# A change to a kernel

A Trainium2 kernel in Tile. Each change is traced through the code before it is run; then its result is given, and at the end why.

## The inputs

From the reference program:

~~~python
D_MODEL = 1024
BATCH = 1
SEQ = 2048
DEPTH = 1
MEM_TOKENS = 256
ROPE_THETA = 10000.0
RMS_EPS = 1e-6
Q_BLOCK = 128
NEG_INF = -1e30
MLA_HEADS = 8
Q_LORA = 256
KV_LORA = 128
MLA_NOPE = 64
MLA_ROPE = 32
MLA_QK = MLA_NOPE + MLA_ROPE
MLA_V = 64
MLA_W = MLA_HEADS * MLA_V
DIFF_HEADS = 4
DIFF_D = 32
DIFF_V = 2 * DIFF_D
DIFF_W = DIFF_HEADS * DIFF_V
MEM_HEADS = 4
MEM_D = 64
MEM_W = MEM_HEADS * MEM_D
D_MIX = MLA_W + DIFF_W + MEM_W
IN_SPLITS = [
    Q_LORA,
    KV_LORA,
    MLA_ROPE,
    DIFF_HEADS * 2 * DIFF_D,
    DIFF_HEADS * 2 * DIFF_D,
    DIFF_W,
    MEM_W,
    D_MIX,
]
D_IN = int(sum(IN_SPLITS))
IN_OFFSETS = [int(v) for v in np.cumsum(IN_SPLITS)[:-1]]
kernel_name = "hymba_mla_diffattn_memory_block"
_drawn_inputs = setup_inputs
def setup_inputs(seed: int = 0) -> dict:
    key = jax.random.key(seed)
    ks = jax.random.split(key, 24)
    f32 = jnp.float32
    def nrm(k, shape, fan_in):
        return jax.random.normal(k, shape, f32) * (fan_in ** -0.5)
    def gain(k, shape):
        return 1.0 + 0.01 * jax.random.normal(k, shape, f32)
    x = jax.random.normal(ks[0], (BATCH, SEQ, D_MODEL), f32)
    mem = jax.random.normal(ks[1], (BATCH, MEM_TOKENS, D_MODEL), f32)
    offsets = jax.random.randint(ks[2], (BATCH, 1), 0, 4096, dtype=jnp.int32)
    positions = offsets + jnp.arange(SEQ, dtype=jnp.int32)[None, :]
    return {
        "x": x,
        "mem": mem,
        "positions": positions,
        "norm_g": gain(ks[3], (DEPTH, D_MODEL)),
        "w_in": nrm(ks[4], (DEPTH, D_MODEL, D_IN), D_MODEL),
        "mla_q_norm_g": gain(ks[5], (DEPTH, Q_LORA)),
        "mla_kv_norm_g": gain(ks[6], (DEPTH, KV_LORA)),
        "w_uq": nrm(ks[7], (DEPTH, Q_LORA, MLA_HEADS * MLA_QK), Q_LORA),
        "w_ukv": nrm(ks[8], (DEPTH, KV_LORA, MLA_HEADS * (MLA_NOPE + MLA_V)), KV_LORA),
        "mla_qn_g": gain(ks[9], (DEPTH, MLA_QK)),
        "mla_kn_g": gain(ks[10], (DEPTH, MLA_QK)),
        "diff_qn_g": gain(ks[11], (DEPTH, DIFF_D)),
        "diff_kn_g": gain(ks[12], (DEPTH, DIFF_D)),
        "diff_lambda": 0.1 * jax.random.normal(ks[13], (DEPTH, 4, DIFF_D), f32),
        "diff_subln_g": gain(ks[14], (DEPTH, DIFF_V)),
        "mem_norm_g": gain(ks[15], (DEPTH, D_MODEL)),
        "w_mem_kv": nrm(ks[16], (DEPTH, D_MODEL, 2 * MEM_W), D_MODEL),
        "mem_qn_g": gain(ks[17], (DEPTH, MEM_D)),
        "mem_kn_g": gain(ks[18], (DEPTH, MEM_D)),
        "w_out": nrm(ks[19], (DEPTH, D_MIX, D_MODEL), D_MIX),
    }
def setup_inputs(seed=0):
    import zlib
    import numpy as np
    out = dict(_drawn_inputs(seed))
    spreads = {}
    factors = {'norm_g': 8.0,
     'mla_q_norm_g': 8.0,
     'mla_kv_norm_g': 8.0,
     'mla_qn_g': 8.0,
     'mla_kn_g': 8.0,
     'diff_qn_g': 8.0,
     'diff_kn_g': 8.0,
     'diff_subln_g': 8.0,
     'mem_norm_g': 8.0,
     'mem_qn_g': 8.0,
     'mem_kn_g': 8.0}
    for name, (base, spread) in spreads.items():
        noise = np.random.default_rng([zlib.crc32(name.encode()), seed]).standard_normal(out[name].shape)
        drawn = base * np.exp(spread * noise) if base else spread * noise
        out[name] = __import__('jax').numpy.asarray(drawn.astype(out[name].dtype))
    for name, factor in factors.items():
        out[name] = (out[name] * factor).astype(out[name].dtype)
    return out
~~~

## The kernel

This version passes the check below. Parts that the changes do not touch are left out, as marked.

~~~python
import math
from contextlib import ExitStack
import numpy as np
import concourse.bass as bass
import concourse.tile as tile
from concourse import mybir
from concourse.masks import make_causal_mask, make_identity, make_lower_triangular
from concourse._compat import with_exitstack
F32 = mybir.dt.float32
F16 = mybir.dt.float16
BF16 = mybir.dt.bfloat16
I32 = mybir.dt.int32
AF = mybir.ActivationFunctionType
ALU = mybir.AluOpType
AX = mybir.AxisListType
P = 128
S = 2048
NT = S // P
NB = 4
DM = 1024
NK = DM // P
EPS = 1e-6
NEG = -1.0e30
WS = 64.0
MS = 32.0
LAM_INIT = 0.8 - 0.6 * math.exp(-0.3 * 0)
def _bc(ap, axis, n):
    ap = ap.unsqueeze(axis)
    shape = list(ap.shape)
    shape[axis] = n
    return ap.broadcast_to(shape)
@with_exitstack
def hybrid_block(ctx: ExitStack, tc: tile.TileContext, x, mem, positions, norm_g, w_in, mla_q_norm_g,
                 mla_kv_norm_g, w_uq, w_ukv, mla_qn_g, mla_kn_g, diff_qn_g, diff_kn_g, diff_lambda,
                 diff_subln_g, mem_norm_g, w_mem_kv, mem_qn_g, mem_kn_g, w_out, out):
    nc = tc.nc
    V, A, G, T, SP = nc.vector, nc.scalar, nc.gpsimd, nc.tensor, nc.sync
    cst = ctx.enter_context(tc.tile_pool(name="cst", bufs=1))
    big = ctx.enter_context(tc.tile_pool(name="big", bufs=22))
    kvp = ctx.enter_context(tc.tile_pool(name="kvp", bufs=5))
    wk = ctx.enter_context(tc.tile_pool(name="wk", bufs=1))
    sm = ctx.enter_context(tc.tile_pool(name="sm", bufs=2))
    dr = ctx.enter_context(tc.tile_pool(name="dr", bufs=1, space=bass.MemoryType.DRAM))
    ps_p = ctx.enter_context(tc.tile_pool(name="ps_p", bufs=2, space=bass.MemoryType.PSUM))
    ps_e = ctx.enter_context(tc.tile_pool(name="ps_e", bufs=3, space=bass.MemoryType.PSUM))
    ps_s = ctx.enter_context(tc.tile_pool(name="ps_s", bufs=2, space=bass.MemoryType.PSUM))
    ps_v = ctx.enter_context(tc.tile_pool(name="ps_v", bufs=1, space=bass.MemoryType.PSUM))
    def stack(shape, name):
        return wk.tile(shape, F16, tag="s2", name=name, bufs=6)
    def bigt(shape, name):
        return big.tile(shape, F16, tag="big", name=name)
    ident = cst.tile([P, P], BF16, name="ident")
    make_identity(nc, ident)
    mask_t = cst.tile([P, P], BF16, name="mask_t")
    make_lower_triangular(nc, mask_t, val=NEG, diag=False)
    mask_e = cst.tile([P, P], BF16, name="mask_e")
    make_causal_mask(nc, mask_e, mask_val=NEG)
    mhalf = cst.tile([P, 1], F32, name="mhalf")
    G.memset(mhalf, -0.5)
    halfpi = cst.tile([P, 1], F32, name="halfpi")
    G.memset(halfpi, math.pi / 2)
    def gain_cols(src, n, name, scale=None, eng=None):
        t = cst.tile([P, n], F32, name=name)
        (eng or SP).dma_start(t, src[0].rearrange("(k p) -> p k", p=P))
        if scale is not None:
            V.tensor_scalar_mul(t, t, scale)
        return t
    def gain_row(src, n, name):
        t = cst.tile([P, n], F32, name=name)
        SP.dma_start(t, src.broadcast_to([P, n]))
        return t
    gx = gain_cols(norm_g, NK, "gx", WS)
    gm = gain_cols(mem_norm_g, NK, "gm", WS, G)
    def rstd_of(ss, shape, name, tag="rstd", eps=EPS):
        r = sm.tile([P, 32 if tag == "rstd" else 8], F32, tag=tag, name=name)
        n = int(np.prod(shape))
        rv = r[:, 0:n]
        if len(shape) == 2:
            rv = rv.rearrange("p (a b) -> p a b", b=shape[1])
        G.tensor_scalar(rv, ss, eps, None, ALU.add)
        m = mhalf
        if len(shape) == 2:
            m = m.unsqueeze(2)
        G.tensor_tensor(rv, rv, m.broadcast_to([P] + list(shape)), ALU.pow)
        return rv
    def stage(name, pool=None):
        if pool is big:
            return big.tile([P, DM], F32, tag="big", name=name)
        if pool is kvp:
            return kvp.tile([P, DM], F32, tag="kT", name=name)
        return wk.tile([P, DM], F32, tag="f4", name=name, bufs=2)
    turned = []
    MPACE = 3
    PACE, NPACE = 6, 6
    def load(dst, src, pace=PACE):
        if 0 < len(turned) < 2 * NPACE:
            with tc.issue_after(turned[max(0, len(turned) - pace)].ins):
                SP.dma_start(dst, src)
        else:
            SP.dma_start(dst, src)
    def fetch_rows(src, name, pool=None, pace=PACE):
        xt = stage(f"xt_{name}", pool)
        load(xt, src, pace)
        return xt
    def turn(dst, src):
        for h in range(2):
            ps = ps_e.tile([P, 512], F32, tag="pe", name="pt")
            for k in range(4):
                T.matmul(ps[:, k * P:k * P + P], lhsT=src[:, (4 * h + k) * P:(4 * h + k + 1) * P], rhs=ident,
                         start=(k == 0), stop=(k == 3), skip_group_check=True)
            d = dst[:, 4 * h:4 * h + 4].rearrange("p k c -> p (k c)")
            last = V.tensor_copy(d, ps) if h else A.activation(d, ps, AF.Copy)
        return last
    def normed_t(xt, name, on_pe=False):
        hi = stack([P, DM], f"xh_{name}")
        ss = sm.tile([P, 1], F32, tag="ss1", name=f"ss_{name}")
        A.activation(hi, xt, AF.Square, scale=1.0 / math.sqrt(DM), accum_out=ss)
        r = rstd_of(ss, [1], f"r_{name}", "rstd_x")
        A.activation(hi, xt, AF.Copy, scale=r)
        ht = bigt([P, 2, NK, P], f"ht_{name}")
        turned.append(turn(ht[:, 0], hi) if on_pe else SP.dma_start_transpose(ht[:, 0], hi))
        lo = stack([P, DM], f"xl_{name}")
        V.scalar_tensor_tensor(lo, xt, r, hi, ALU.mult, ALU.subtract)
        turned.append(turn(ht[:, 1], lo) if on_pe else SP.dma_start_transpose(ht[:, 1], lo))
        return ht
    def load_w(w, cols, gains, name, out, pool=None, ahead=2, pace=PACE):
        n = sum(c for _, c in cols)
        kpu = 2 if n > 256 else 4
        def fetch(i):
            st = stage(f"wst_{name}{i}", pool).rearrange("p (k c) -> p k c", k=2)
            at = 0
            for c0, c in cols:
                load(st[:, :, at:at + c], w[0, 2 * i * P:(2 * i + 2) * P, c0:c0 + c].rearrange("(k p) c -> p k c", p=P), pace)
                at += c
            return st
        sts = [fetch(i) for i in range(ahead - 1)]
        yield 1.0
        for i in range(NK // 2):
            if i + ahead - 1 < NK // 2:
                sts.append(fetch(i + ahead - 1))
                yield 1.0
            st = sts[i]
            if 2 * i % kpu == 0:
                wt = bigt([P, kpu, 2, 1024 // kpu], f"w_{name}{i}")
            for k in range(2):
                g = gains[:, 2 * i + k:2 * i + k + 1]
                dst = wt[:, (2 * i + k) % kpu]
                A.activation(dst[:, 0, :n], st[:, k, :n], AF.Copy, scale=g)
                V.scalar_tensor_tensor(dst[:, 1, :n], st[:, k, :n], g, dst[:, 0, :n], ALU.mult, ALU.subtract)
                out.append(dst)
            yield 1.0
    def project(ps, ht, units, n):
        for k in range(NK):
            wt = units[k]
            T.matmul(ps[:, :n], lhsT=ht[:, 0, k], rhs=wt[:, 0, :n], start=(k == 0), stop=False)
            T.matmul(ps[:, :n], lhsT=ht[:, 0, k], rhs=wt[:, 1, :n], start=False, stop=False)
            T.matmul(ps[:, :n], lhsT=ht[:, 1, k], rhs=wt[:, 0, :n], start=False, stop=(k == NK - 1))
    def project_block(hts, units, n, dst):
        for t in range(4):
            ps = ps_p.tile([P, 512], F32, tag="pp", name="pp")
            project(ps, hts[t], units, n)
            A.activation(dst[:, t, 0:n], ps[:, :n], AF.Copy, scale=1.0 / WS)
            yield 0.01 * n
    def new_qkv(name):
        return wk.tile([P, 4, 256], F32, tag="qkv", name=name, bufs=2)
    def tmp4(name):
        return wk.tile([P, 1024], F32, tag="t4", name=name, bufs=2)
    top = tc.cur_priority
    tc.cur_priority = top + 1000
    g_mk = gain_row(mem_kn_g, 64, "g_mk")
    g_mq = gain_row(mem_qn_g, 64, "g_mq")
    V.tensor_tensor(g_mk, g_mk, g_mq, ALU.mult)
    mk = []
    mv = kvp.tile([P, 2, 4, 130], F16, tag="V", name="mv", bufs=5)
    mem_left = [0]
    def mem_kv():
        units = []
        xts = []
        for t in range(2):
            xts.append(fetch_rows(mem[0, t * P:(t + 1) * P, :], f"m{t}", big, MPACE))
            yield 1.0
        yield from load_w(w_mem_kv, [(0, 512)], gm, "mkv", units, kvp, pace=MPACE)
        hts = []
        for t in range(2):
            hts.append(normed_t(xts[t], f"m{t}"))
            yield 1.0
        kv = tmp4("mem_kv").rearrange("p (t c) -> p t c", t=2)
        for t in range(2):
            ps = ps_p.tile([P, 512], F32, tag="pp", name="pp")
            project(ps, hts[t], units, 512)
            A.activation(kv[:, t, :], ps, AF.Copy, scale=1.0 / WS)
            yield 5.0
        sq = tmp4("mem_sq")[:, 0:512].rearrange("p (t c) -> p t c", t=2)
        A.activation(sq, kv[:, 0:2, 0:256], AF.Square, scale=1.0 / 8.0)
        ss = sm.tile([P, 8], F32, tag="yss", name="mem_ss")
        V.reduce_sum(ss[:, 0:8], sq.rearrange("p t (h d) -> p (t h) d", d=64), axis=AX.X)
        r = rstd_of(ss[:, 0:8], [8], "mem_r", "rstd_x")
        kn = tmp4("mem_kn")[:, 0:512].rearrange("p (t h d) -> p t h d", t=2, d=64)
        rr = _bc(r.rearrange("p (t h) -> p t h", h=4), 3, 64)
        V.tensor_tensor(kn, kv[:, 0:2, 0:256].rearrange("p t (h d) -> p t h d", d=64), rr, ALU.mult)
        kn = kn.rearrange("p t h d -> p (t h) d")
        V.tensor_tensor(kn, kn, _bc(g_mk, 1, 8), ALU.mult)
        s1 = stack([P, 8, 2, 64], "mem_s1")
        s2 = stack([P, 8, 128], "mem_s2")
        A.activation(s1, _bc(kn, 2, 2), AF.Copy)
        V.tensor_tensor(s2[:, :, 0:64], kn, s1[:, :, 0, :], ALU.subtract)
        G.memset(s2[:, :, 64:128], MS)
        mk12 = kvp.tile([P, 2, 2, 4, P], F16, tag="kT", name="mk12")
        mk.extend([mk12[:, 0], mk12[:, 1]])
        SP.dma_start_transpose(mk[0].rearrange("p t h k -> p (t h) k"), s1.rearrange("p a b c -> p (a b c)"))
        SP.dma_start_transpose(mk[1].rearrange("p t h k -> p (t h) k"), s2.rearrange("p a c -> p (a c)"))
        vv = kv[:, 0:2, 256:512].rearrange("p t (h d) -> p t h d", d=64)
        A.activation(mv[:, :, :, 0:64], vv, AF.Copy)
        V.tensor_tensor(mv[:, :, :, 65:129], vv, mv[:, :, :, 0:64], ALU.subtract)
        G.memset(mv[:, :, :, 64:65], WS)
        mem_left.clear()
        yield 1.0
    cos_t = cst.tile([P, NT, 16], F32, name="cos_t")
    sin_t = cst.tile([P, NT, 16], F32, name="sin_t")
    def rope_tables():
        w1 = tmp4("rp1")
        w2 = tmp4("rp2")
        pos_i = w2[:, 768:784].bitcast(I32)
        SP.dma_start(pos_i, positions[0].rearrange("(t p) -> p t", p=P))
        pos_f = w2[:, 784:800]
        V.tensor_copy(pos_f, pos_i)
        inv = np.float32(10000.0) ** (-np.arange(0, 32, 2, dtype=np.float32) / np.float32(32))
        inv_t = w2[:, 800:816]
        for i in range(16):
            G.memset(inv_t[:, i:i + 1], float(inv[i]))
        ang = w1[:, 0:256]
        k = w1[:, 256:512]
        h = w1[:, 512:768]
        r = w1[:, 768:1024]
        a3 = ang.rearrange("p (t f) -> p t f", f=16)
        V.tensor_tensor(a3, _bc(pos_f, 2, 16), _bc(inv_t, 1, NT), ALU.mult)
        magic = 12582912.0
        V.tensor_scalar(k, ang, 1.0 / math.pi, magic, ALU.mult, ALU.add)
        V.tensor_scalar_sub(k, k, magic)
        p1 = 201.0 / 64.0
        p2 = math.pi - p1
        e2 = 2.0 ** (math.floor(math.log2(p2)) - 10)
        p2 = math.floor(p2 / e2) * e2
        p3 = math.pi - p1 - p2
        V.scalar_tensor_tensor(r, k, -p1, ang, ALU.mult, ALU.add)
        V.scalar_tensor_tensor(r, k, -p2, r, ALU.mult, ALU.add)
        V.scalar_tensor_tensor(r, k, -p3, r, ALU.mult, ALU.add)
        V.tensor_scalar(h, k, 0.5, -0.25, ALU.mult, ALU.add)
        V.tensor_scalar_add(h, h, magic)
        V.tensor_scalar_sub(h, h, magic)
        V.scalar_tensor_tensor(h, h, -2.0, k, ALU.mult, ALU.add)
        V.tensor_scalar(h, h, -2.0, 1.0, ALU.mult, ALU.add)
        V.scalar_tensor_tensor(w2[:, 0:256], r, -1.0, r, ALU.mult, ALU.max)
        A.activation(w2[:, 256:512], r, AF.Sin)
        A.activation(w2[:, 512:768], w2[:, 0:256], AF.Sin, scale=-1.0, bias=halfpi)
        V.tensor_tensor(sin_t.rearrange("p t f -> p (t f)"), w2[:, 256:512], h, ALU.mult)
        V.tensor_tensor(cos_t.rearrange("p t f -> p (t f)"), w2[:, 512:768], h, ALU.mult)
    g_dq = gain_row(diff_qn_g, 32, "g_dq")
    g_dk = gain_row(diff_kn_g, 32, "g_dk")
    g_q = gain_row(mla_qn_g, 96, "g_q")
    g_k = gain_row(mla_kn_g, 96, "g_k")
    g_n = cst.tile([P, 64], F32, name="g_n")
    V.tensor_tensor(g_n, g_q[:, 0:64], g_k[:, 0:64], ALU.mult)
    g_wo = cst.tile([P, 1], F32, name="g_wo")
    for i in range(2):
        SP.dma_start(g_wo[64 * i:64 * i + 64, :], diff_subln_g[0].rearrange("(p o) -> p o", o=1))
    V.tensor_scalar_mul(g_wo, g_wo, (1.0 - LAM_INIT) * WS)
    lamw = tmp4("lamw")
    lamt = lamw[:, 0:128].rearrange("p (a b) -> p a b", b=32)
    SP.dma_start(lamt.rearrange("p a b -> p (a b)"), diff_lambda.rearrange("o a b -> o (a b)").broadcast_to([P, 128]))
    lamp = lamw[:, 128:192].rearrange("p (a b) -> p a b", b=32)
    lams = cst.tile([P, 2], F32, name="lams")
    neglam = cst.tile([P, 1], F32, name="neglam")
    V.tensor_tensor(lamp, lamt[:, 0:4:2, :], lamt[:, 1:4:2, :], ALU.mult)
    V.reduce_sum(lams, lamp, axis=AX.X)
    A.activation(lams, lams, AF.Exp)
    V.tensor_tensor(neglam, lams[:, 1:2], lams[:, 0:1], ALU.subtract)
    V.tensor_scalar_sub(neglam, neglam, LAM_INIT)
    tc.cur_priority = top
    def rope_tabs(b, g, name):
        tb = wk.tile([P, 2, 4, 32], F32, tag="rtab", name=f"rt_{name}", bufs=1)
        c = cos_t[:, 4 * b:4 * b + 4, :]
        s = sin_t[:, 4 * b:4 * b + 4, :]
        g1, g2 = _bc(g[:, 0:16], 1, 4), _bc(g[:, 16:32], 1, 4)
        G.tensor_tensor(tb[:, 0, :, 0:16], c, g1, ALU.mult)
        G.tensor_tensor(tb[:, 0, :, 16:32], c, g2, ALU.mult)
        G.tensor_tensor(tb[:, 1, :, 0:16], s, g2, ALU.mult)
        G.tensor_tensor(tb[:, 1, :, 16:32], s, g1, ALU.mult)
        return tb
    def rope(dst, src, tb, nh, eng, name):
        tmp = tmp4(f"rtmp_{name}")[:, 0:128 * nh].rearrange("p (t h d) -> p t h d", t=4, d=32)
        C = _bc(tb[:, 0], 2, nh)
        Sn = _bc(tb[:, 1], 2, nh)
        eng.tensor_tensor(dst, src, C, ALU.mult)
        eng.tensor_tensor(tmp[..., 0:16], src[..., 16:32], Sn[..., 0:16], ALU.mult)
        eng.tensor_tensor(tmp[..., 16:32], src[..., 0:16], Sn[..., 16:32], ALU.mult)
        eng.tensor_tensor(dst[..., 0:16], dst[..., 0:16], tmp[..., 0:16], ALU.subtract)
        eng.tensor_tensor(dst[..., 16:32], dst[..., 16:32], tmp[..., 16:32], ALU.add)
    def rope_in_place(q, tb, nh, eng, tmp):
        tmp = tmp.rearrange("p (t h d) -> p t h d", t=4, d=32)
        C = _bc(tb[:, 0], 2, nh)
        Sn = _bc(tb[:, 1], 2, nh)
        eng.tensor_tensor(tmp[..., 0:16], q[..., 16:32], Sn[..., 0:16], ALU.mult)
        eng.tensor_tensor(tmp[..., 16:32], q[..., 0:16], Sn[..., 16:32], ALU.mult)
        eng.tensor_tensor(q, q, C, ALU.mult)
        eng.tensor_tensor(q[..., 0:16], q[..., 0:16], tmp[..., 0:16], ALU.subtract)
        eng.tensor_tensor(q[..., 16:32], q[..., 16:32], tmp[..., 16:32], ALU.add)
    zsc = dr.tile([3, P, NT, 2 * P], F32, name="zsc")
    part = dr.tile([P, NT, DM], F32, name="part")
    ysc = dr.tile([P, NB, 8, 1024], F16, name="ysc")
    hts = []
    def put_v(vt, ps):
        A.activation(vt[:, :, 0:64], ps, AF.Copy, scale=1.0 / WS)
        V.scalar_tensor_tensor(vt[:, :, 65:129], ps, 1.0 / WS, vt[:, :, 0:64], ALU.mult, ALU.subtract)
    def put_gate(z, ps):
        A.activation(z, ps, AF.Tanh, scale=0.5 / WS)
        V.scalar_tensor_tensor(z, z, 1.0, ps, ALU.add, ALU.mult)
    def new_qb(shape, name):
        return wk.tile(shape, F16, tag="qB", name=name, bufs=5)
    ready = set()
    EB = 1
    class Step:
        pass
    def est_block(st, i, nmap, mcol, lhs, rhs):
        b = st.b
        mx = sm.tile([P, nmap, 4, 2], F32, tag="mx", name=f"mx{i}_{st.name}", bufs=2)
        fold = b >= EB
        for m in range(nmap):
            for t in range(4):
                if fold and t % 2 == 0:
                    er = wk.tile([P, 2, 512], BF16, tag="er", name="er", bufs=1)
                for c in range(b + 1):
                    ps = ps_e.tile([P, 512], F32, tag="pe", name="pe")
                    n = (4 if c < b else t + 1) * P
                    T.matmul(ps[:, 0:n], lhsT=lhs(m, t), rhs=rhs(m, c, n // P), start=True, stop=c < b)
                    if c == b:
                        T.matmul(ps[:, t * P:n], lhsT=ident, rhs=mask_e, start=False, stop=True)
                    if not fold:
# ... lines 339 to 341 left out
                    else:
                        ec = wk.tile([P, 512], BF16, tag="ec", name="ec", bufs=4)
                        A.activation(ec[:, 0:n], ps[:, 0:n], AF.Copy)
                        V.tensor_tensor(er[:, t % 2, 0:n], er[:, t % 2, 0:n], ec[:, 0:n], ALU.max)
                    yield 0.5
                if fold and t % 2:
                    for n in (256, 128, 64):
                        V.tensor_tensor(er[:, :, 0:n], er[:, :, 0:n], er[:, :, n:2 * n], ALU.max)
                    V.reduce_max(mx[:, m, t - 1:t + 1, 0], er[:, :, 0:64], axis=AX.X)
        if b == 1 and not fold:
            mr = sm.tile([P, nmap * 4], F32, tag="mr", name=f"mr{i}_{st.name}", bufs=2)
# ... lines 353 to 358 left out
    def prep_d(st, units):
        g, b, nm = st.g, st.b, st.name
        qk = new_qkv(f"qkv_{nm}")[:, :, 0:256]
        vt = kvp.tile([P, 4, 2, 130], F16, tag="V", name=f"V_{nm}", bufs=5)
        st.z = wk.tile([P, 4, P], F32, tag="zt", name=f"zt_{nm}", bufs=3)
        G.memset(vt[:, :, :, 64:65], 1.0)
        for t in range(4):
            ps = ps_p.tile([P, 512], F32, tag="pp", name="pp")
# ... lines 367 to 371 left out
        sq = tmp4(f"sq_{nm}")
        A.activation(sq.rearrange("p (t c) -> p t c", t=4), qk, AF.Square, scale=1.0 / math.sqrt(32))
        yield 1.0
        ss = sm.tile([P, 32], F32, tag="ss", name=f"ss_{nm}")
# ... lines 376 to 386 left out
        kT = kvp.tile([P, 2, 4, 2, P], F16, tag="kT", name=f"kT_{nm}")
# ... lines 388 to 414 left out
        for i in range(2):
# ... lines 416 to 418 left out
            SP.dma_start_transpose(st.qB[i].rearrange("p t m k -> p (t m) k"), st.qs[i].rearrange("p t m r d -> p (t m r d)"))
            ready.add((st.name, i))
            yield 1.0
    class Map:
        def __init__(self, scale, scores, vtile, njt, diag0, unit, done):
            self.scale, self.scores, self.vtile, self.njt, self.diag0 = scale, scores, vtile, njt, diag0
            self.unit, self.done = unit, done
        def cost(self, j):
            return self.unit * (4 - max(0, j - self.diag0)) / 4
        def head(self, j):
            t0 = max(0, j - self.diag0)
            n = (4 - t0) * P
            ps = ps_s.tile([P, 512], F32, tag="st", name="st")
            self.scores(ps, j, t0, n, j >= self.diag0)
            p32 = wk.tile([P, 512], F32, tag="p32", name="p32", bufs=4)
            plo = wk.tile([P, 512], F16, tag="plo", name="plo", bufs=4)
            phi = p32.bitcast(BF16).rearrange("p (n t) -> p n t", t=2)[:, :, 1]
            A.activation(p32[:, :n], ps[:, :n], AF.Exp, scale=self.scale)
            V.tensor_tensor(plo[:, :n], p32[:, :n], phi[:, :n], ALU.subtract)
            return t0, phi, plo
        def tail(self, j, t0, phi, plo):
            if j == 0:
                self.pv = ps_v.tile([P, 4, P], F32, tag="pv", name="pv")
# ... lines 442 to 453 left out
            rl = sm.tile([P, 4], F32, tag="rl", name="rl", bufs=4)
# ... lines 455 to 457 left out
        def low(self, j, t0, plo):
            pvv, vt = self.pv, self.vtile(j)
            for t in range(t0, 4):
                c = slice((t - t0) * P, (t - t0 + 1) * P)
                last["pv"] = T.matmul(pvv[:, t, 0:65], lhsT=plo[:, c], rhs=vt[:, 0:65], start=False,
                                      stop=(j == self.njt - 1), skip_group_check=True)
    def new_ys(ct, b):
        return wk.tile([P, 2, 4, P], F16, tag="ys", name=f"ys{ct}_{b}", bufs=1)
    def finish(st, y, ct, ys, keep=False):
# ... lines 467 to 470 left out
        yt = wk.tile([P, 2, 4, P], F16, tag="yt", name=f"yt{ct}_{b}", bufs=1)
# ... lines 472 to 474 left out
        else:
            SP.dma_start(ysc[:, b, ct, :], yt.rearrange("p h t k -> p (h t k)"))
            stored.add((b, ct))
        yield 1.0
    last = {}
    stored = set()
    def await_y(b, cs):
        while any((b, c) not in stored for c in cs):
            yield 0.5
    def maps_d(st):
        b = st.b
        y = wk.tile([P, 4, 2, 64], F32, tag="y", name=f"y_{st.name}", bufs=2)
        maps = []
        for m in range(4):
            h = m // 2
            def scores(ps, j, t0, n, diag, m=m, h=h):
                T.matmul(ps[:, :n], lhsT=st.kTs[j // 4][0:97, h, j % 4, m % 2, :], rhs=st.qB[h][0:97, t0:4, m % 2, :],
                         start=True, stop=not diag)
                if diag:
                    T.matmul(ps[:, 0:P], lhsT=ident, rhs=mask_t, start=False, stop=True)
            def done(o, rl, m=m, h=h):
                if m % 2 == 0:
                    V.tensor_tensor(y[:, :, h, :], o, _bc(rl, 2, 64), ALU.mult)
                    return None
                V.tensor_scalar_mul(rl, rl, neglam)
                for t in range(4):
                    V.scalar_tensor_tensor(y[:, t, h, :], o[:, t, :], rl[:, t:t + 1], y[:, t, h, :], ALU.mult, ALU.add)
                return post_d(st, y) if m == 3 else None
            maps.append(Map(1.0 / math.sqrt(32), scores, lambda j, h=h: st.Vs[j // 4][:, j % 4, h, :], 4 * b + 4, 4 * b,
                            0.6, done))
        return maps
    def post_d(st, y):
        y8 = y.rearrange("p t h d -> p (t h) d")
        ss = sm.tile([P, 8], F32, tag="yss", name=f"yss_{st.name}")
# ... lines 509 to 522 left out
    def prep_m(st, units):
        b, nm = st.b, st.name
        qkv = new_qkv(f"qkv_{nm}")[:, :, 0:256]
        for t in range(4):
            ps = ps_p.tile([P, 512], F32, tag="pp", name="pp")
            project(ps, hts[4 * b + t], units, 512)
            A.activation(qkv[:, t], ps[:, 0:256], AF.Copy, scale=1.0 / WS)
            zt = wk.tile([P, 256], F32, tag="zc", name=f"zc2{b}{t}", bufs=2)
# ... lines 531 to 535 left out
        A.activation(sq, qkv, AF.Square, scale=1.0 / 8.0)
        yield 1.0
        ss = sm.tile([P, 32], F32, tag="ss", name=f"ss_{nm}")
# ... lines 539 to 547 left out
        st.qA = kvp.tile([P, 2, 4, 2, P], F16, tag="kT", name=f"qA_{nm}")
# ... lines 549 to 558 left out
    def est_m(st):
# ... lines 560 to 564 left out
        mx = sm.tile([P, 2, 4, 2], F32, tag="mx", name=f"mx_{nm}", bufs=2)
        for i in range(2):
            for t in range(4):
                ps = ps_e.tile([P, 512], F32, tag="pe", name="pe")
# ... lines 569 to 575 left out
            SP.dma_start_transpose(st.qB[i].rearrange("p t m k -> p (t m) k"), qm.rearrange("p t m r d -> p (t m r d)"))
            ready.add((nm, i))
            yield 0.5
    def maps_m(st):
# ... lines 580 to 582 left out
        for i in range(2):
            z = wk.tile([P, 4, P], F32, tag="zt", name=f"zt_{st.name}{i}", bufs=3)
            SP.dma_start(z, zsc[2, :, 4 * st.b:4 * st.b + 4, P * i:P * i + P])
            st.z.append(z)
        for h in range(4):
            def scores(ps, j, t0, n, diag, h=h):
                T.matmul(ps, lhsT=mk[0][:, j, h, :], rhs=st.qA[:, h // 2, :, h % 2, :], start=True, stop=False)
                T.matmul(ps, lhsT=mk[1][:, j, h, :], rhs=st.qB[h // 2][:, :, h % 2, :], start=False, stop=True)
            def done(o, rl, h=h):
                hp, i = h // 2, h % 2
                if i == 0:
                    ys[hp] = wk.tile([P, 4, 2, 64], F32, tag="y", name=f"y_{st.name}{hp}", bufs=2)
                V.tensor_tensor(ys[hp][:, :, i, :], o, _bc(rl, 2, 64), ALU.mult)
                return post_y(st, ys[hp], st.z[hp], 6 + hp) if i else None
            maps.append(Map(1.0 / 8.0, scores, lambda j, h=h: mv[:, j, h, :], 2, 2, 0.8, done))
        return maps
    def post_y(st, y, z, ct):
        yf = y.rearrange("p t h d -> p t (h d)")
        V.tensor_tensor(yf, yf, z, ALU.mult)
        yield 1.0
        yield from finish(st, yf, ct, new_ys(ct, st.b), keep=st.name == steps[-1].name)
    def gates(b, chunk, units):
        for t in range(4):
            ps = ps_p.tile([P, 512], F32, tag="pp", name="pp")
            project(ps, hts[4 * b + t], units, 256)
            zt = wk.tile([P, 256], F32, tag="zc", name=f"zc{chunk}{b}{t}", bufs=2)
            A.activation(zt, ps[:, 0:256], AF.Tanh, scale=0.5 / WS)
            V.scalar_tensor_tensor(zt, zt, 1.0, ps[:, 0:256], ALU.add, ALU.mult)
            SP.dma_start(zsc[chunk, :, 4 * b + t, :], zt)
            yield 2.6
# ... lines 613 to 615 left out
    lkv_d = dr.tile([P, NB, 1024], F16, name="lkv_d")
    lq_d = dr.tile([P, NB, 2048], F16, name="lq_d")
    def f16_tmp(name):
        return tmp4(name).bitcast(F16)
    def kv_latents():
        units = []
        yield from load_w(w_in, [(256, 160)], gx, "lk", units)
        for b in range(NB):
            kl = new_qkv(f"kl{b}")[:, :, 0:160]
            yield from project_block(hts[4 * b:4 * b + 4], units, 160, kl)
            sq = tmp4(f"lsk{b}")[:, 0:640].rearrange("p (t c) -> p t c", t=4)
            A.activation(sq[:, :, 0:128], kl[:, :, 0:128], AF.Square, scale=1.0 / math.sqrt(128))
            A.activation(sq[:, :, 128:160], kl[:, :, 128:160], AF.Square, scale=1.0 / math.sqrt(96))
            yield 1.0
            ss = sm.tile([P, 4], F32, tag="ssl", name=f"sslk{b}")
            sk = cst.tile([P, 4], F32, name=f"sskr{b}")
# ... lines 632 to 636 left out
            kr = cst.tile([P, 4, 32], F32, name=f"krot{b}")
# ... lines 638 to 652 left out
    def q_latents():
        units = []
        yield from load_w(w_in, [(0, 256)], gx, "lq", units)
        for b in range(NB):
# ... lines 657 to 661 left out
            ss = sm.tile([P, 4], F32, tag="ssl", name=f"sslq{b}")
# ... lines 663 to 680 left out
    def load_a_weights():
# ... lines 682 to 694 left out
        for src, rows, n, gains, dst, name in ((w_uq, 2, 768, gq, wuq, "uq"), (w_ukv, 1, 1024, gkv, wukv, "ukv")):
            for c in range(rows):
                f = wk.tile([P, 1024], F32, tag="f4", name=f"f_{name}{c}", bufs=2)
# ... lines 698 to 712 left out
    AB = [int(c) for c in str(13)]
    def new_v(b, nm):
        if b in AB:
            return bigt([P, 4, 2, 130], f"V_{nm}")
        return kvp.tile([P, 4, 2, 130], F16, tag="V", name=f"V_{nm}", bufs=5)
    def prep_a(st):
# ... lines 719 to 725 left out
        for t in range(4):
            ps = ps_p.tile([P, 512], F32, tag="pp", name="pp")
# ... lines 728 to 743 left out
        ss = sm.tile([P, 2, 8], F32, tag="ssa", name=f"ss_{nm}")
        for i, m in enumerate((sqt, knt)):
            sk = m[:, 768:1024].rearrange("p (t h d) -> p t h d", t=2, d=64)
            A.activation(sk, kn[:, 2 * i:2 * i + 2, :, 0:64], AF.Square, scale=1.0 / math.sqrt(96))
            V.reduce_sum(ss[:, 1, 4 * i:4 * i + 4], sk.rearrange("p t h d -> p (t h) d"), axis=AX.X)
        A.activation(sq, q, AF.Square, scale=1.0 / math.sqrt(96))
        yield 1.0
        V.reduce_sum(ss[:, 0, :], sq.rearrange("p t h d -> p (t h) d"), axis=AX.X)
        V.tensor_tensor(kn[..., 0:64], kn[..., 0:64], _bc(_bc(g_n, 1, 2), 1, 4), ALU.mult)
        yield 1.0
        s4 = ss[:, 1, :].rearrange("p (t h) -> p t h", h=2)
        G.tensor_tensor(s4, s4, _bc(ss_kr[b], 2, 2), ALU.add)
        r = rstd_of(ss.rearrange("p a b -> p (a b)"), [16], f"r_{nm}")
        rq = r[:, 0:8].rearrange("p (t h) -> p t h", h=2)
# ... lines 758 to 769 left out
        kT = bigt([P, 2, 4, 2, P], f"kT_{nm}") if b in AB else kvp.tile([P, 2, 4, 2, P], F16, tag="kT", name=f"kT_{nm}")
# ... lines 771 to 790 left out
        for h in range(2):
            yield from est_block(st, h, 1, lambda m: st.qs[h][:, 0, :, 96], lambda m, t: st.qB[h][0:96, 0, t, :],
                                 lambda m, c, n: st.kTs[c][0:96, h, 0:n, 0, :])
            SP.dma_start_transpose(st.qB[h][:, 0], st.qs[h][:, 0].rearrange("p t d -> p (t d)"))
            ready.add((nm, h))
            yield 1.0
    def maps_a(st):
# ... lines 798 to 800 left out
        st.z = wk.tile([P, 4, P], F32, tag="zt", name=f"zt_{st.name}", bufs=3)
        SP.dma_start(st.z, zsc[g // 2, :, 4 * b:4 * b + 4, P * (g % 2):P * (g % 2) + P])
        y = wk.tile([P, 4, 2, 64], F32, tag="y", name=f"y_{st.name}", bufs=2)
        maps = []
        for h in range(2):
            def scores(ps, j, t0, n, diag, h=h):
                kt = st.kTs[j // 4]
                q = st.qB[h]
                T.matmul(ps[:, :n], lhsT=kt[0:97, h, j % 4, 0, :], rhs=q[0:97, 0, t0:4, :], start=True, stop=False)
                T.matmul(ps[:, :n], lhsT=kt[0:96, h, j % 4, 0, :], rhs=q[0:96, 1, t0:4, :], start=False, stop=False)
                T.matmul(ps[:, :n], lhsT=kt[0:96, h, j % 4, 1, :], rhs=q[0:96, 0, t0:4, :], start=False, stop=not diag)
                if diag:
                    T.matmul(ps[:, 0:P], lhsT=ident, rhs=mask_t, start=False, stop=True)
            def done(o, rl, h=h):
                V.tensor_tensor(y[:, :, h, :], o, _bc(rl, 2, 64), ALU.mult)
                return post_y(st, y, st.z, st.g) if h else None
            maps.append(Map(1.0 / math.sqrt(96), scores, lambda j, h=h: st.Vs[j // 4][:, j % 4, h, :], 4 * b + 4, 4 * b,
                            1.0, done))
        return maps
    wout = {}
    def load_wout(cs):
        for c in cs:
            f = wk.tile([P, 1024], F32, tag="f4", name=f"f_wo{c}", bufs=2)
            SP.dma_start(f, w_out[0, c * P:(c + 1) * P, :])
            yield 1.0
            wt = bigt([P, 2, 1024], f"wo{c}")
            s = g_wo if c in (4, 5) else WS
            A.activation(wt[:, 0, :], f, AF.Copy, scale=s)
            V.scalar_tensor_tensor(wt[:, 1, :], f, s, wt[:, 0, :], ALU.mult, ALU.subtract)
            wout[c] = wt
            yield 1.0
    def y_pair(b, c):
        yt = bigt([P, 2, 2, 512], f"yl{b}{c}")
        SP.dma_start(yt.rearrange("p c h k -> p (c h k)"), ysc[:, b, c:c + 2, :].rearrange("p c n -> p (c n)"))
        return yt
    def out_tile(yt, t, hf, acc):
        ps = ps_p.tile([P, 512], F32, tag="pp", name="pp")
        tk = slice(P * t, P * t + P)
        o = slice(512 * hf, 512 * hf + 512)
        n = len(yt)
        for i, (c, y) in enumerate(yt):
            T.matmul(ps, lhsT=y[:, 0, tk], rhs=wout[c][:, 0, o], start=(i == 0), stop=False)
            T.matmul(ps, lhsT=y[:, 0, tk], rhs=wout[c][:, 1, o], start=False, stop=False)
            T.matmul(ps, lhsT=y[:, 1, tk], rhs=wout[c][:, 0, o], start=False, stop=(i == n - 1))
        V.scalar_tensor_tensor(acc, ps, 0.5 / WS, acc, ALU.mult, ALU.add)
    def out_dm():
        yield from load_wout(range(4, 8))
        for b in range(NB):
            yield from await_y(b, range(4, 8))
            yts = [y_pair(b, 4), y_pair(b, 6)]
            yt = [(4 + i, yts[i // 2][:, i % 2]) for i in range(4)]
            for t in range(4):
                i = 4 * b + t
                xr = wk.tile([P, DM], F32, tag="f4", name=f"xr{i}", bufs=2)
                SP.dma_start(xr, x[0, P * i:P * i + P, :])
                yield 0.5
                for hf in range(2):
                    out_tile(yt, t, hf, xr[:, 512 * hf:512 * hf + 512])
                    yield 2.6
                SP.dma_start(part[:, i, :], xr)
        yield from load_wout(range(0, 4))
    def out_a(b):
        yield from await_y(b, range(0, 4))
        yts = [y_pair(b, 0), y_pair(b, 2)]
        yt = [(i, yts[i // 2][:, i % 2]) for i in range(4)]
        for t in range(4):
            i = 4 * b + t
            xr = wk.tile([P, DM], F32, tag="f4", name=f"xa{i}", bufs=2)
            SP.dma_start(xr, part[:, i, :])
            yield 0.5
            for hf in range(2):
                out_tile(yt, t, hf, xr[:, 512 * hf:512 * hf + 512])
                yield 2.6
            SP.dma_start(out[0, P * i:P * i + P, :], xr)
    HELD = 4
    def out_last():
        b = NB - 1
        yield from await_y(b, range(0, 3))
        y01 = y_pair(b, 0)
        y2 = bigt([P, 2, 2, 512], "yl_last")
        SP.dma_start(y2[:, 0].rearrange("p h k -> p (h k)"), ysc[:, b, 2, :])
        last["acc"] = []
        yt = [(0, y01[:, 0]), (1, y01[:, 1]), (2, y2[:, 0])]
        for t in range(4):
            acc = big.tile([P, DM], F32, tag="big", name=f"acc{t}")
            last["acc"].append(acc)
            SP.dma_start(acc, part[:, 4 * b + t, :])
            yield 0.5
            for hf in range(2):
                if 2 * t + hf < 8 - HELD:
                    out_tile(yt, t, hf, acc[:, 512 * hf:512 * hf + 512])
                    yield 2.0
        last["yt"] = yt
    def out_tail():
        b = NB - 1
        with tc.issue_after(last["pv"].ins):
            for k in range(8 - HELD, 8):
                t, hf = k // 2, k % 2
                out_tile(last["yt"], t, hf, last["acc"][t][:, 512 * hf:512 * hf + 512])
        y3 = last["y"].rearrange("p h t k -> p h (t k)")
        for t in range(4):
            i = 4 * b + t
            acc = last["acc"][t]
            for hf in range(2):
                o = slice(512 * hf, 512 * hf + 512)
                out_tile([(3, y3)], t, hf, acc[:, o])
                SP.dma_start(out[0, P * i:P * i + P, o], acc[:, o])
    zcol = 1440
    d_cols = [[(416 + 128 * g, 128), (672 + 128 * g, 128), (928 + 128 * g, 128), (zcol + 512 + 128 * g, 128)]
              for g in range(2)]
    z_cols = [(zcol, 256), (zcol + 256, 256), (zcol + 768, 256)]
    units = {"m": [], "d": []}
    started = []
    def d_prep(st):
        if st.b == 0 and st.g:
            units["d"] = []
            yield from load_w(w_in, d_cols[st.g], gx, f"d{st.g}", units["d"])
        while len(units["d"]) < NK:
            yield 0.5
        yield from prep_d(st, units["d"])
    def d_feed():
        rope_tables()
        yield from load_w(w_in, d_cols[0], gx, "d0", units["d"])
    def x_feed():
        while not started:
            yield 0.5
        xt = fetch_rows(x[0, 4 * P:5 * P, :], "x4")
        for i in range(4, NT):
            nx = fetch_rows(x[0, P * i + P:P * i + 2 * P, :], f"x{i + 1}") if i + 1 < NT else None
            hts.append(normed_t(xt, f"x{i}"))
            xt = nx
            yield 1.0
    def m_prep(st):
        b = st.b
        if b == 0:
            def row(i):
                xts.append(fetch_rows(x[0, P * i:P * i + P, :], f"x{i}", big))
            def norm(i):
                hts.append(normed_t(xts[i], f"x{i}", True))
            xts = []
            row(0)
            lw = load_w(w_in, [(1184, 256), z_cols[2]], gx, "m", units["m"], kvp, 3)
            next(lw)
            row(1)
            norm(0)
            yield next(lw)
            yield next(lw)
            row(2)
            yield next(lw)
            yield next(lw)
            norm(1)
            row(3)
            yield from lw
            norm(2)
            yield 1.0
            norm(3)
            yield 1.0
            started.append(0)
        while len(hts) < 4 * b + 4:
            yield 0.5
        yield from prep_m(st, units["m"])
        if b == 1:
            yield from est_m(steps[0])
        if b:
            yield from est_m(st)
    def a_prep(st):
        if st.g == 0 and st.b == 0:
            yield from load_a_weights()
        yield from prep_a(st)
    def z_feed(chunk):
        zu = []
        yield from load_w(w_in, [z_cols[chunk]], gx, f"z{chunk}", zu)
        for b in range(NB):
            yield from gates(b, chunk, zu)
        z_left.remove(chunk)
    steps = []
    for kind, ng in (("m", 1), ("d", 2), ("a", 4)):
        for g in range(ng):
            for b in range(NB):
                st = Step()
                st.kind, st.g, st.b, st.name = kind, g, b, f"{kind}{g}{b}"
                st.prev = steps[-1] if b else None
                rows = (4 * b + 2.5)
                if kind == "d":
                    st.cost, st.pcost = 4 * (rows * 0.6 + 0.3) + 0.6, 20.5 + 17 + 8 * (b + 1) + (8 if b == 0 else 0)
                    st.maps, st.prep = maps_d, d_prep
                elif kind == "m":
                    st.cost, st.pcost = 4 * 1.8 + 0.4, 27 + 9 + 4 * (0, 2, 1, 1)[b] + (16 if b == 0 else 0)
                    st.maps, st.prep = maps_m, m_prep
                else:
                    st.cost, st.pcost = 2 * (rows + 0.2) + 0.2, 6.4 + 15 + 4 * (b + 1)
                    st.maps, st.prep = maps_a, a_prep
                steps.append(st)
    at, pos = {}, 0.0
    for st in steps:
        at[st.name] = pos
        pos += st.cost
    end = pos
    class Task:
        def __init__(self, gen, total, lo, hi, knee=None):
            self.gen, self.cum = gen, 0.0
            self.points = [(0.0, lo), knee or (0.0, lo), (total, hi)]
        def key(self):
            i = 1 if self.cum >= self.points[1][0] else 0
            (c0, p0), (c1, p1) = self.points[i:i + 2]
            return p0 + (p1 - p0) * min(1.0, (self.cum - c0) / (c1 - c0))
        def advance(self):
            try:
                self.cum += next(self.gen)
                return True
            except StopIteration:
                return False
    LEAD = 11.0
    POST = 8.0
    START = -60.0
    prep_q, lo = [], START
    for st in steps:
        hi = max(at[st.name] - LEAD, lo + 4.0)
        if st.name == "m00":
            hi = -35.0
        prep_q.append((Task(st.prep(st), st.pcost, lo, hi), st))
        lo = hi
    fills = [
        Task(mem_kv(), 24, -55.0, -35.0),
        Task(x_feed(), 12, -50.0, 0.0),
        Task(d_feed(), 8, -10.0, 10.0),
        Task(z_feed(0), 50, at["d00"] - 20.0, at["d03"] + 5.0),
        Task(kv_latents(), 52, at["d03"] + 10.0, at["d10"] - 10.0),
        Task(q_latents(), 72, at["d10"] - 10.0, at["d12"] + 5.0),
        Task(z_feed(1), 50, at["d13"] - 30.0, at["a00"] - 5.0),
        Task(out_dm(), 110, at["a00"] - 15.0, at["a30"] - 20.0,
             (30.0, at["a00"] + 0.0)),
        Task(out_a(0), 23, at["a31"] + 6.0, at["a32"] + 3.0),
        Task(out_a(1), 23, at["a32"] + 4.0, at["a33"] + 3.0),
        Task(out_a(2), 23, at["a33"] + 5.0, at["a33"] + 8.0),
        Task(out_last(), 18, at["a33"] + 16.0, end - 2.0),
    ]
    def unit_list():
        for st in steps:
            while (st.name, 0) not in ready:
                yield None
            c = 0.0
            maps = st.maps(st)
            for k, mp in enumerate(maps):
                while (st.name, 2 * k // len(maps)) not in ready:
                    yield None
                for j in range(mp.njt):
                    yield st, mp, j, at[st.name] + c
                    c += mp.cost(j)
    FP = 150
    QP = 200
    EP = 200
    DEPTH = 2
    ulist = unit_list()
    heads, posts = [], []
    def more_heads():
        while len(heads) < DEPTH:
            u = next(ulist, None)
            if u is None:
                return
            st, mp, j, p0 = u
            heads.append((mp, j, p0, mp.head(j)))
    while True:
        cand = []
        if prep_q:
            cand.append((prep_q[0][0].key(), 0, prep_q[0]))
        for f in fills:
            cand.append((f.key(), 1, f))
        if posts:
            cand.append((posts[0].key(), 1, posts[0]))
        more_heads()
        if heads:
            cand.append((heads[0][2], 2, None))
        if not cand:
            break
        k, kind, it = min(cand, key=lambda v: v[:2])
        if kind == 0:
            tc.cur_priority += EP
            more = it[0].advance()
            tc.cur_priority -= EP
            if not more:
                prep_q.pop(0)
        elif kind == 1:
            off = QP if it in posts else FP
            tc.cur_priority += off
            more = it.advance()
            tc.cur_priority -= off
            if not more:
                (posts if it in posts else fills).remove(it)
        else:
            mp, j, p0, h = heads.pop(0)
            more_heads()
            post = mp.tail(j, *h)
            if post is not None:
                posts.append(Task(post, 6.0, p0 + 1, p0 + POST))
                if len(posts) > 1:
                    while posts[0].advance():
                        pass
                    posts.pop(0)
    out_tail()
_INS = ['x', 'mem', 'positions', 'norm_g', 'w_in', 'mla_q_norm_g', 'mla_kv_norm_g', 'w_uq', 'w_ukv', 'mla_qn_g',
        'mla_kn_g', 'diff_qn_g', 'diff_kn_g', 'diff_lambda', 'diff_subln_g', 'mem_norm_g', 'w_mem_kv', 'mem_qn_g',
        'mem_kn_g', 'w_out']
def kernel(**inputs):
    import concourse.bacc as bacc
    from concourse.bass_utils import run_bass_kernel_spmd
    nc = bacc.Bacc("TRN2", target_bir_lowering=False, num_devices=1)
    arrays, args = {}, []
    for name in _INS:
        a = np.ascontiguousarray(inputs[name])
        arrays[f"in_{name}_dram"] = a
        args.append(nc.dram_tensor(f"in_{name}_dram", a.shape, mybir.dt.from_np(a.dtype), kind="ExternalInput").ap())
    args.append(nc.dram_tensor("out_0_dram", (1, S, DM), F32, kind="ExternalOutput").ap())
# ... lines 1114 to 1118 left out
~~~

## The check

Each version is built for the chip and then run in the instruction-level simulator with its race detector on. The run must end, and the outputs must be finite and agree with the reference within bounds. A version can fail by a data race, a semaphore race, a deadlock, NaN or inf, wrong values, a read of memory that it has not written, or a refusal by the build. The simulator fills memory that was never written with NaN and refuses most reads of bytes that still belong to an earlier tile. Tile gives a tile its slot at its first write; tiles of one tag take their slots in the order in which the code first writes them, while other ready work may be reordered; a deadlock over slots is found when the kernel is built.

## Change 1, to the kernel above

~~~diff
--- before.py
+++ after.py
@@ -57,8 +57,6 @@
     make_causal_mask(nc, mask_e, mask_val=NEG)
     mhalf = cst.tile([P, 1], F32, name="mhalf")
     G.memset(mhalf, -0.5)
-    halfpi = cst.tile([P, 1], F32, name="halfpi")
-    G.memset(halfpi, math.pi / 2)
     def gain_cols(src, n, name, scale=None, eng=None):
         t = cst.tile([P, n], F32, name=name)
         (eng or SP).dma_start(t, src[0].rearrange("(k p) -> p k", p=P))
@@ -250,9 +248,10 @@
         V.tensor_scalar_sub(h, h, magic)
         V.scalar_tensor_tensor(h, h, -2.0, k, ALU.mult, ALU.add)
         V.tensor_scalar(h, h, -2.0, 1.0, ALU.mult, ALU.add)
-        V.scalar_tensor_tensor(w2[:, 0:256], r, -1.0, r, ALU.mult, ALU.max)
-        A.activation(w2[:, 256:512], r, AF.Sin)
-        A.activation(w2[:, 512:768], w2[:, 0:256], AF.Sin, scale=-1.0, bias=halfpi)
+        V.scalar_tensor_tensor(ang, r, -1.0, r, ALU.mult, ALU.max)
+        V.tensor_scalar(k, ang, -1.0, math.pi / 2, ALU.mult, ALU.add)
+        V.tensor_copy(ang, r)
+        A.activation(w2[:, 256:768], w1[:, 0:512], AF.Sin)
         V.tensor_tensor(sin_t.rearrange("p t f -> p (t f)"), w2[:, 256:512], h, ALU.mult)
         V.tensor_tensor(cos_t.rearrange("p t f -> p (t f)"), w2[:, 512:768], h, ALU.mult)
     g_dq = gain_row(diff_qn_g, 32, "g_dq")
@@ -918,8 +917,10 @@
         while len(units["d"]) < NK:
             yield 0.5
         yield from prep_d(st, units["d"])
+    def tables():
+        rope_tables()
+        yield 1.0
     def d_feed():
-        rope_tables()
         yield from load_w(w_in, d_cols[0], gx, "d0", units["d"])
     def x_feed():
         while not started:
@@ -1022,6 +1023,7 @@
         lo = hi
     fills = [
         Task(mem_kv(), 24, -55.0, -35.0),
+        Task(tables(), 1, -30.0, -30.0),
         Task(x_feed(), 12, -50.0, 0.0),
         Task(d_feed(), 8, -10.0, 10.0),
         Task(z_feed(0), 50, at["d00"] - 20.0, at["d03"] + 5.0),
~~~

### Trace

1. Hunks in order.
 - Hunk 1 removes the `cst` tile `halfpi` and its GpSimd memset.
 - Hunk 2, in `rope_tables`: |r| goes to `ang` (w1[0:256]) instead of w2[0:256]; `k` (w1[256:512]) becomes π/2 − |r|; `ang` becomes a copy of r; one Sin reads w1[0:512] and writes w2[256:768].
 - Hunk 3 wraps `rope_tables()` in the generator `tables` and takes it out of `d_feed`.
 - Hunk 4 adds `Task(tables(), 1, -30.0, -30.0)`. The pool tag touched is "t4" (`tmp4`, bufs=2).

2. Is `halfpi` still read? Its one printed reader was `bias=halfpi`, which hunk 2 removes. The left-out parts belong to functions with no visible need for it, and nothing more can be read there. Removing one [P,1] tile only frees space.

3. Are `ang` and `k` dead when overwritten? `ang` is last read by `V.scalar_tensor_tensor(r, k, -p1, ang, ...)`; the -p2 and -p3 lines read only k and r. `k` is last read by `V.scalar_tensor_tensor(h, h, -2.0, k, ...)`, and the following h line reads only h. Both reads come before the new writes in the code, and Tile tracks the WAR dependencies. h (512:768) and r (768:1024) are not overwritten.

4. Values. `ang` = max(−r, r) = |r|. `k` = −|r| + π/2, one fp32 chain like the old scale −1 plus bias. Then `V.tensor_copy(ang, r)` overwrites |r| after k has read it, again an ordered WAR. Columns 0:256 of w1 hold r and 256:512 hold π/2 − |r|. The output w2[256:512] is sin r, and w2[512:768] is sin(π/2 − |r|) = cos r. The two final multiplies read exactly those columns. k was round(angle/π), so |r| is about π/2 at most and both arguments stay within about ±π/2, as before.

5. Overlap and unwritten bytes. The Sin output ends at 768, while `pos_i`, `pos_f` and `inv_t` sit at 768:816. w2[0:256] is no longer written and no printed line reads it. All 512 input columns are written by the copy and by k. Input and output are [P,512] fp32 in SBUF, legal for ScalarE. The DVE operands are SBUF fp32 with immediates, starting at partition 0.

6. Does the new place in the emission break tag "t4"? Danger: if w1 and w2 were first written while `mem_kv` held `kv`, the second would wait for kv's release, and kv's reader, the Square into `mem_sq`, would queue behind it for a slot. That would be a cycle. `mem_kv` runs from −55 to −35 over 24. Its yields sum to 2 (rows), 1+3+4=8 (load_w), 2 (norms), 10 (projections) and 1, so 23 in all. Its key is −36.7 after cum 22 and −35.8 after 23, and `key` is capped at −35. The main loop takes the smallest key, so mem_kv ends before −30. The cycle cannot form.

7. What of the m preps? m00's key runs −60 to −35 and is capped at −35, so it is exhausted first. `started` is appended after cum 8, key −56.2, before x_feed's first key of −50. x_feed then appends at −50, −45.8, −41.7 and −37.5, making len(hts)=8, so m01 starts without waiting.

8. m01 runs from −35 to 7.6−11=−3.4 over 27+9+8=44. A key of −30 corresponds to cum 7. Its loop over t projects 512 columns; its yield is left out, but about 5 (as in mem_kv) would put the task inside that loop after about two projections. The printed tiles up to the end of the loop use tags "qkv", "pp" and "zc"; `sq` is first written by the Square after the loop. Even were the yield smaller, the position is only earlier in the loop. So m01 has no live t4 tile.

9. Inside tables: w2 is first written by the positions DMA, then w1 by the `a3` multiply. These are two tiles in two slots, with no yield between them and no third t4 tile. Their predecessors `mem_sq` and `mem_kn` have all their readers emitted already. `lamw` precedes all of these.

10. Task arithmetic: points (0,−30), (0,−30), (1,−30); i=1 and the divisor is 1, so there is no division by zero. The next advance raises StopIteration and removes the task.

11. Do cos/sin readers come later? d00's prep starts at key 22.8−11=11.8 and the latents later still; tables is emitted at −30. `d_feed` still fills `units["d"]` through `yield from`, so `prep_d` is fed.

12. Engine neighbours: the Sin on ScalarE reads what `k` and the copy wrote on DVE, and on DVE `k` reads the `ang` just written, which is read-after-write across ops. The Trainium skill's Vector engine page warns that the drain does not cover this; Tile emits the needed semaphores.

13. Weighing: no fault found. The riskiest access is w1 and w2 taking the t4 slots at −30, closed by mem_kv's cap at −35 and by m01 still being in its projection loop. The forecast is a pass.

Verdict before the run: it passes the check (chance of passing: 94 in 100).

### Result

The version passed the check.

## Why change 1 passed

A near version deadlocked:

~~~text
DeadlockException: Deadlock detected!
Tile xt_x8_648 (needed by I-649, InstDMACopy from kernel.py::98) is waiting for a slot of tag 'f4' of pool 'wk' (bufs=2); all of that tag's slots are held by xt_x6_514, xt_x7_608.
Tile rp1_558 (needed by I-578, InstTensorTensor from kernel.py::234) is waiting for a slot of tag 't4' of pool 'wk' (bufs=2); all of that tag's slots are held by mem_kv_531, rp2_559.
Tile V_d10_5809 (needed by I-5811, InstMemset from kernel.py::363) is waiting for a slot of tag 'V' of pool 'kvp' (bufs=5); all of that tag's slots are held by V_d00_1750, V_d01_2205, V_d02_2832, V_d03_3955, mv_110.
[cut]
~~~

From that version to this one:

~~~diff
--- before.py
+++ after.py
@@ -1024,5 +1024,5 @@
     fills = [
         Task(mem_kv(), 24, -55.0, -35.0),
-        Task(tables(), 1, -45.0, -45.0),
+        Task(tables(), 1, -30.0, -30.0),
         Task(x_feed(), 12, -50.0, 0.0),
         Task(d_feed(), 8, -10.0, 10.0),
~~~

The weakest place is where `rope_tables` falls among the two slots of tag `t4`. Tile's stated rule is that tiles of one tag are first written in code order. `rope_tables` keeps `rp1` and `rp2` live together, while `mem_kv` holds `kv` across `yield 5.0` and frees it only through readers emitted later, the first of them the Square into `mem_sq`, also a `t4` tile through `tmp4`.

In the near version `Task(tables(), 1, -45.0, -45.0)` met exactly that. `mem_kv` has key -55 + 20·12/24 = -45.0 after its first 12 of yields. The tie goes to the earlier entry in `fills`, so `mem_kv` advances once, writes `kv` and reaches cum 17, key -40.8. `tables` then runs: `rp2` takes the other slot with its positions DMA, and `rp1` waits. The message says so: `rp1_558` waits while the slots "are held by mem_kv_531, rp2_559". The release of `kv` sits behind `rp1` in tag order, so the wait closes on itself. The waits on `f4` and `V` are likely consequences.

At -30 the task comes after `mem_kv`, whose key never exceeds its `hi` of -35, so `kv`, `mem_sq` and `mem_kn` have all their readers emitted. The scheduler's `min(cand, key=lambda v: v[:2])` guarantees that.

On a chip. No chip run of this version is shown, and a pass in the simulator leaves that open.

The trace in hindsight. The forecast was right. Step 6 decided it: it described the cycle of the near version and closed it by the cap at -35. Its recount holds: the yields sum to 2 + 8 + 2 + 10 + 1 = 23, with keys -36.7 at 22 and -35.8 at 23.

Step 8 is false in "Even were the yield smaller, the position is only earlier in the loop". A smaller yield needs more trips to reach cum 7, so the position is later; with 0.5 a trip the four trips give only 2 and the loop would be over. The "about 5" was a guess on a left-out line. The pass settles that `m01` causes no slot deadlock at -30, not where in `prep_m` it stands.

To carry over. When a task that needs both slots of a two-slot tag is moved in a key-ordered emission, compute the other generators' keys at that point, ties included, and check that none is suspended at a yield while holding a tile of the tag whose release needs a later tile of it.
